# A change to a kernel

A Trainium2 kernel in raw Bass. Each change is traced through the code before it is run; then its result is given, and at the end why.

## The inputs

From the reference program:

~~~python
D_MODEL = 1024
BATCH = 1
SEQ = 512
DEPTH = 1
N_MIXERS = 2
POOL_EXPAND = 2
D_POOL = POOL_EXPAND * D_MODEL
POOL_WINDOWS = (2, 4, 8, 16)
N_POOL_GROUPS = len(POOL_WINDOWS)
POOL_GROUP = D_POOL // N_POOL_GROUPS
HEAD_DIM = 64
N_HEADS = D_MODEL // HEAD_DIM
N_KV = 4
HPG = N_HEADS // N_KV
D_ATT = N_HEADS * HEAD_DIM
D_KV = N_KV * HEAD_DIM
N_BRANCH = 3
CMP_BLOCK = 32
CMP_STRIDE = 16
CMP_HIDDEN = 4 * HEAD_DIM
SEL_BLOCK = 64
SEL_TOPN = 8
WINDOW = 256
Q_BLOCK = 64
NSA_SPLITS = (D_ATT, D_KV, D_KV, D_KV, D_KV, D_KV, D_KV, D_ATT, N_BRANCH * N_HEADS)
NSA_VALUE_SLOTS = (2, 4, 6)
D_NSA_IN = sum(NSA_SPLITS)
N_POOL_LAYERS = (DEPTH + N_MIXERS - 1) // N_MIXERS
N_NSA_LAYERS = DEPTH // N_MIXERS
DN_ALPHA = (2.0 * DEPTH) ** 0.25
DN_BETA = (8.0 * DEPTH) ** -0.25
LN_EPS = 1e-5
NEG_INF = -1e30
FORCE_SCORE = 1e9
CHUNK = 64
MIX_WIDTH = D_MODEL
CONV_W = MIX_WIDTH // 2
LRU_W = MIX_WIDTH - CONV_W
N_CONV_HEADS = 8
N_LRU_HEADS = 8
CONV_HD = CONV_W // N_CONV_HEADS
def setup_inputs(seed=0):
    out = dict(first_inputs(seed))
    for name, value in second_inputs(seed + 1).items():
        if name != "x":
            out[name + "_2"] = value
    return out
def setup_inputs(seed=0):
    import zlib
    import numpy as np
    out = dict(_drawn_inputs(seed))
    spreads = {}
    factors = {'pool_scale': 8.0,
     'norm1_g_2': 5.534,
     'conv_b_b_2': 3.409,
     'b_r_2': 21.672,
     'b_i_2': 8.0,
     'gn_a_2': 52.439,
     'gn_b_2': 59.463,
     'norm2_g_2': 25.721,
     'final_g_2': 25.55}
    for name, (base, spread) in spreads.items():
        noise = np.random.default_rng([zlib.crc32(name.encode()), seed]).standard_normal(out[name].shape)
        drawn = base * np.exp(spread * noise) if base else spread * noise
        out[name] = __import__('jax').numpy.asarray(drawn.astype(out[name].dtype))
    for name, factor in factors.items():
        out[name] = (out[name] * factor).astype(out[name].dtype)
    return out
~~~

## The kernel

This version passes the check below. Parts that the changes do not touch are left out, as marked.

~~~python
import concourse.bass as bass
from concourse import mybir
from contextlib import ExitStack
P = 128
T = 512
NT = T // P
DM = 1024
KD = DM // P
WINDOWS = (2, 4, 8, 16)
NG = len(WINDOWS)
GC = 4
PAD = 16
# ... lines 13 to 25 left out
LATE = dict(zip((*range(0, 4), *range(4, 80, 3), *range(92, 123, 2)),
                [(1, 0, n) for n in range(2, 6)] + [(2, 1, n) for n in range(6)] + [(1, 1, n) for n in range(6)]
                + [(1, half, n) for half in range(2) for n in (6, 7)] + [(2, 1, 6), (2, 1, 7)]
                + [(2, 0, n) for n in range(8)] + [(3, half, n) for half in range(2) for n in range(8)]))
# ... lines 30 to 37 left out
NIN = NG * 8
NWO = 16
NRES = 6
NSEQ = NIN + NWO - NRES
FIRST2 = NIN + NWO
NJ = 4
LAST = NJ - 1
NSPLIT = 5 * LAST + 2
REST = T - P
XR, GR, GCT, XA, GB = range(5)
# ... lines 48 to 53 stand in the diff
RING = 8
PLACES = (108, 116, 124, 132, 32, 148, 40, 48)
STEPS = NT * HEADS
REST_MEAN = 24
SLOTS = HEADS * TOPK
LN_EPS = 1e-5
EPS = 1e-6
ALPHA = 2.0 ** 0.25
LOWEST = -3.0e38
C_C, C_SCALE = 0, 8
C_CONVA, C_CONVB = 24, 36
C_CBB, C_BR, C_BI, C_LAM, C_GNA, C_GNB, NPAR = 52, 56, 60, 64, 68, 72, 76
def mixers_and_peer(nc, x, xT, par, ln_g, ln_b, w_in, w_grp, w_out, w_ada, b_ada, norm1, w_in2,
# ... lines 67 to 69 left out
    with ExitStack() as ctx:
        def sb(name, shape, dt=f32):
            return ctx.enter_context(nc.sbuf_tensor(name, shape, dt))
        def sem(name):
            return ctx.enter_context(nc.semaphore(name))
        XRES = (nc.sbuf_base + 31) // 32 * 32
        xres = sb("xres", [P, NT, DM])
        ADA = (nc.sbuf_base + 31) // 32 * 32
        ada = sb("ada", [P, 6, DM])
        LNW = (nc.sbuf_base + 31) // 32 * 32
        lnw = sb("lnw", [P, 2, DM])
        ident = sb("ident", [P, P])
# ... lines 82 to 88 left out
        stats = sb("stats", [P, 17])
# ... lines 90 to 95 left out
        def view(kb, n):
            at = int(kb * KB)
            return arena[:, at:at + n]
# ... lines 99 to 123 left out
        wres_hl = parts("wres_hl", 76, 4, DM)
        wres2_hl = parts("wres2_hl", 60, NRES - 4, DM)
        h1tmp = view(108, 2 * DM).rearrange("p (a f) -> p a f", a=2)
        junk1 = view(118.375, DM)
        h1T_hl = parts("h1T_hl", 0, KD, T)
        wout2 = view(60, KD * DM).rearrange("p (k f) -> p k f", k=KD)
        yT = view(92, 2 * NJ * T).rearrange("p (t k f) -> p t k f", t=NT, k=2 * NJ)
        tmp = [view(108 + 2.015625 * i, T + 4) for i in range(15)]
        xrp, cx, rt, iu, den, aa, om, hh, gg, gcs, vp, ya, sqa, sqb, rn = tmp
        sq_hi = nc.alloc_sbuf_tensor_at("sq_hi", [P, 2, T], f32r, offset=LNW)
        sq_lo = nc.alloc_sbuf_tensor_at("sq_lo", [P, 2, T], f32r, offset=LNW + DM * 4)
        bdr = view(140, NJ * P).rearrange("p (j f) -> p j f", j=NJ)
        bdi = view(142, NJ * P).rearrange("p (j f) -> p j f", j=NJ)
        xtmp = view(140, DM)
        w_last = {GCT: view(148, DM), XA: view(152, DM), GB: view(52, DM)}
        h1_first = view(56, KD * P).rearrange("p (k t) -> p k t", k=KD)
        h1_rest = view(40, KD * REST).rearrange("p (k t) -> p k t", k=KD)
        gc1 = sqa1 = lnw[:, 1, 640:640 + REST]
        vp1 = view(140, REST + 2)
        rn1 = view(140, REST)
        ya1 = view(142, REST)
# ... lines 145 to 150 stand in the diff
        cand = lnw[:, 1, 256:512].rearrange("p (a b) -> p a b", a=TOPK)
        gate, dots, acts = (lnw[:, 1, 512 + 32 * i:544 + 32 * i].rearrange("p (e n) -> p e n", e=2) for i in range(3))
        idxf = lnw[:, 1, 608:624]
# ... lines 154 to 159 stand in the diff
        h2next = junk2 = ada[:, 4, :]
        coef = stats[:, 4:6]
        fing = ada[:, 1, :]
        def slot(n):
            return view(PLACES[n % RING], 2 * DM)
        def hl_of(n):
            if NSEQ <= n < FIRST2:
                i = n - NSEQ
                return wres_hl[:, i, :, :] if i < 4 else wres2_hl[:, i - 4, :, :]
# ... lines 169 to 172 left out
        def raw_of(n):
            if NSEQ <= n < FIRST2:
                i = n - NSEQ
                return view((76 + 8 * i if i < 4 else 60 + 8 * (i - 4)) + 4, DM)
            r = n % WSLOTS
            if r < WSLOTS - 1:
                return view(32 + 8 * r + 4, DM)
            return lnw[:, 1, :] if n < NSEQ else view(152, DM)
# ... lines 181 to 193 left out
        topv = sb("topv", [P, 2, TOPK])
        topi = sb("topi", [P, 2, TOPK], u32)
# ... lines 196 to 206 left out
        ps = [ctx.enter_context(nc.psum_tensor(f"ps{i}", [P, T], f32)) for i in range(8)]
        par_in, bada_in, x_in, ln_in = map(sem, ("par_in", "bada_in", "x_in", "ln_in"))
        xT_in = [sem(f"xT_in{i}") for i in range(KD)]
# ... lines 210 to 220 left out
        bd_in, keys_in, wout2_in, fing_in = map(sem, ("bd_in", "keys_in", "wout2_in", "fing_in"))
# ... lines 222 to 225 left out
        u_ready = sem("u_ready")
# ... lines 227 to 238 left out
        lam_exp, lam_one, lam_ln, lrate_ready = map(sem, ("lam_exp", "lam_one", "lam_ln", "lrate_ready"))
        bd_zero = sem("bd_zero")
        last_in = {s: sem(f"last_in{s}") for s in (GCT, XA, GB)}
        h1_whole = sem("h1_whole")
# ... lines 243 to 245 left out
        xr_copied, gg_ready, gc_copied, sig_ready, sq_ready = map(
            sem, ("xr_copied", "gg_ready", "gc_copied", "sig_ready", "sq_ready"))
        sqhi_ready, sqlo_ready = sem("sqhi_ready"), sem("sqlo_ready")
        cx_ready, yb_ready, ya_ready, yT_ready = map(sem, ("cx_ready", "yb_ready", "ya_ready", "yT_ready"))
        v_ready = sem("v_ready")
        tanh_ready = sem("tanh_ready")
        om_ready, om_root = sem("om_ready"), sem("om_root")
        var_ready, row_ready, root_ready = sem("var_ready"), sem("row_ready"), sem("root_ready")
        late_sq = sem("late_sq")
        rn_ready = sem("rn_ready")
        h2n_ready = sem("h2n_ready")
        y2_mm, y2_read, h2_ready, h2_tr, h2T_ready = map(
            sem, ("y2_mm", "y2_read", "h2_ready", "h2_tr", "h2T_ready"))
        q_mm, q_copied, score_mm, score_ready = map(sem, ("q_mm", "q_copied", "score_mm", "score_ready"))
        arr = [sem(f"arr{r}") for r in range(RING)]
        slot_free = sem("slot_free")
        pool_go = sem("pool_go")
# ... lines 263 to 268 stand in the diff
        out_ready, out_stored = sem("out_ready"), sem("out_stored")
        inv_ready, last_scaled, low_half, high_half = map(sem, ("inv_ready", "last_scaled", "low_half", "high_half"))
        COLUMNS = {None: slice(0, T), 0: slice(0, P), 1: slice(P, T)}
        def root_of(n):
            return rn if n % 2 == 0 else den
        def query_out(h):
            return ps[6 + h % 2][:, 2 * NKEYS:2 * NKEYS + P]
        def score_out(h, c):
            return ps[6 + c][:, h % 2 * NKEYS:(h % 2 + 1) * NKEYS]
        block = ctx.enter_context(nc.Block())
        def row_on_all(row):
            return row.rearrange("(a n) -> a n", a=1).to_broadcast([P, DM])
        @block.sync
        def _(sp):
            def load_chunk(n):
# ... lines 284 to 288 left out
                if n < NIN:
                    src = w_in[n // 8, n % 8, :, :]
                elif n < FIRST2:
                    src = w_out[n - NIN, :, :]
                else:
                    src = w_in2[(n - FIRST2) // 5, (n - FIRST2) % 5, :, :]
                sp.dma_start(raw_of(n), src).then_inc(raw_arrival(n)[0], 16)
# ... lines 296 to 310 left out
            sp.dma_start(pars[:, :], par).then_inc(par_in, 16)
# ... lines 312 to 318 left out
            for t in range(NT):
                sp.dma_start(xres[:, t, :], x[t * P:(t + 1) * P, :]).then_inc(x_in, 16)
# ... lines 321 to 326 left out
            sp.dma_start(lnw[:, 0, :], row_on_all(ln_g)).then_inc(ln_in, 16)
            sp.dma_start(lnw[:, 1, :], row_on_all(ln_b)).then_inc(ln_in, 16)
# ... lines 329 to 339 left out
            sp.dma_start(keys.rearrange("p h n -> p (h n)"), keysT).then_inc(keys_in, 16)
# ... lines 341 to 346 left out
            for s, after in ((GB, 5 * LAST - 1), (GCT, 5 * LAST), (XA, 5 * LAST)):
                sp.wait_ge(w_mm, mm_count(FIRST2 + after))
                sp.dma_start(w_last[s], w_in2[LAST, s, :, :]).then_inc(last_in[s], 16)
            sp.wait_ge(w_mm, mm_count(FIRST2 + NSPLIT - 1))
            sp.wait_ge(h1_whole, 3)
            for n, h in enumerate((0, 2)):
                c = slice(h * DM, (HEADS if n else 2) * DM)
                sp.dma_start(wq.rearrange("p h k f -> p (h k f)")[:, c], w_q[:, c]).then_inc(wq_in[n], 16)
            sp.wait_ge(out_ready, 2 * NT - 2)
            sp.wait_ge(arr[RING - 1], 16 * (STEPS * TOPK // RING))
            sp.dma_start(out[0:(NT - 1) * P, :].rearrange("(t p) f -> p t f", p=P),
                         xres[:, 0:NT - 1, :]).then_inc(out_stored, 16)
# ... lines 359 to 362 left out
        def _(pool):
            nc.gpsimd.memset(ident[:, :], 0.0).then_inc(consts, 1)
# ... lines 365 to 381 left out
            nc.gpsimd.memset(ada[:, :, :], 0.0).then_inc(ada_zero, 1)
# ... lines 383 to 385 left out
            pool.wait_ge(x_hi, KD)
# ... lines 387 to 411 left out
        def _(pe):
            mm = nc.tensor.matmul
# ... lines 414 to 417 left out
            def chunk_mm(dst, w, x_hl, x_ready=None, halves=None):
                for k in range(KD):
# ... lines 420 to 425 left out
                    if halves is not None and k % (KD // 2) == 0:
                        pe.wait_ge(halves, 2 * NT - 1 + k // (KD // 2))
                    c = slice(k * P, (k + 1) * P)
                    last = split_mm(dst[:, :], (w[:, 0, c], w[:, 1, c]), (x_hl[:, k, 0, :], x_hl[:, k, 1, :]),
                                    k == 0, k == KD - 1)
                last.then_inc(w_mm, 1)
# ... lines 432 to 434 left out
            def sum_ada(p):
# ... lines 436 to 442 left out
                mm(ada_bank(p)[:, :], lhsT=ones, rhs=ada_part(p), start=True, stop=True).then_inc(acc_mm, 1)
            for g in range(NG):
# ... lines 445 to 452 left out
                for d in range(GC):
                    for c in range(GC):
# ... lines 455 to 457 left out
                        last = split_mm(ps[d][:, :], (wgrp_hi[:, c, f], wgrp_lo[:, c, f]),
                                        (pooled_hi[:, c, :], pooled_lo[:, c, :]), c == 0, c == GC - 1)
                    last.then_inc(grp_mm, 1)
            def wout_mm(c, t, first, final):
                bank = ps[4 * (c // 8) + t]
                w = hl_of(NIN + c)
                for i in range(2):
                    k, f = 2 * (c % 8) + i, slice(i * T, (i + 1) * T)
                    tok = slice(t * P, (t + 1) * P)
                    last = split_mm(bank[:, :], (yin_hi[:, k, tok], yin_lo[:, k, tok]), (w[:, 0, f], w[:, 1, f]),
                                    first and i == 0, final and i == 1)
                return last
            for c in range(NWO - NRES):
# ... lines 471 to 479 left out
                for t in range(NT):
                    if c == 0:
                        pe.wait_ge(yin_ready, NKP - NT + t + 1)
                    last = wout_mm(c, t, c % 8 == 0, c == 7)
                last.then_inc(w_mm, 1)
            def transpose_h1(t):
                for b in range(2):
                    pe.wait_ge(h1_ready, 2 * t + b + 1)
                    for k in range(4 * b, 4 * b + 4):
                        last = nc.tensor.transpose(ps[4 * b + t][:, (k % 4) * P:(k % 4 + 1) * P],
                                                   h1tmp[:, t % 2, k * P:(k + 1) * P], ident[:, :])
                    last.then_inc(h1_tr, 1)
            for t in range(NT):
                for c in range(NWO - NRES, NWO):
                    if t == 0:
                        pe.wait_ge(lo_ready, NIN + c + 1)
                    last = wout_mm(c, t, False, c == NWO - 1)
                    if t >= 2 and c == NWO - NRES:
                        transpose_h1(t - 2)
                last.then_inc(yout_mm, 1)
# ... lines 500 to 507 left out
            def head_means(n):
                pe.wait_ge(vconsts, 1)
                pe.wait_ge(sq_ready, n + 1)
                if n >= 2:
                    pe.wait_ge(rn_ready, n - 1)
# ... lines 513 to 522 left out
            def last_mm(s, h1, ks):
                for k in ks:
                    part = mm(ps[s][:, 0:h1.shape[-1]], lhsT=w_last[s][:, k * P:(k + 1) * P], rhs=h1[:, k, :],
                              start=k == 0, stop=k == KD - 1)
                if ks[-1] == KD - 1:
                    part.then_inc(w_mm, 1)
            read_by = {XR: xr_copied, GR: gg_ready, GCT: gc_copied, XA: v_ready, GB: ya_ready}
            for j in range(NJ):
                for s in range(5):
                    n = FIRST2 + 5 * j + s
                    if j == LAST and s >= GCT:
                        pe.wait_ge(last_in[s], 16)
                        pe.wait_ge(h1_whole, 1)
# ... lines 536 to 549 left out
                    if s == GR:
                        pe.wait_ge(bd_in, 64)
                        pe.wait_ge(cx_ready, j + 1)
                        if j:
                            pe.wait_ge(rn_ready, 2 * j)
                        else:
                            pe.wait_ge(ada_scaled, 4)
                        mm(ps[5][:, :], lhsT=bdr[:, j, :], rhs=cx[:, 0:T], start=True, stop=True).then_inc(gates_mm, 1)
                        mm(ps[6][:, :], lhsT=bdi[:, j, :], rhs=cx[:, 0:T], start=True, stop=True).then_inc(gates_mm, 1)
            def wout2_mm(t, half, n):
                bank = ps[Y2_BANK[t] + half]
                k = W_OUT2_ORDER[n]
                last = mm(bank[:, :], lhsT=yT[:, t, k, :], rhs=wout2[:, k, half * T:(half + 1) * T],
                          start=n == 0, stop=n == KD - 1)
                if n == KD - 1:
                    last.then_inc(y2_mm, 1)
            pe.sem_inc(slot_free, RING - 3)
            pe.wait_ge(yT_ready, 2 * NJ - 2)
# ... lines 568 to 571 left out
            pe.wait_ge(gg_ready, NJ)
            for n in range(2):
                wout2_mm(0, 1, n)
            head_means(2 * NJ - 2)
            head_means(2 * NJ - 1)
            for n in range(2, 6):
                wout2_mm(0, 1, n)
            pe.wait_ge(yT_ready, 2 * NJ)
            for half in range(2):
# ... lines 581 to 589 stand in the diff
                                               src[:, k * P:(k + 1) * P], ident[:, :])
                last.then_inc(h2_tr, 1)
            def query(h, dst):
                for k in range(KD):
                    last = mm(dst, lhsT=wq[:, h % HEADS, k, :],
                              rhs=h2T[:, k, :], start=(k == 0), stop=(k == KD - 1))
                last.then_inc(q_mm, 1)
            def score(h):
                for c in range(2):
                    r = slice(DKH * c, DKH * c + DKH)
# ... lines 600 to 626 stand in the diff
            pe.wait_ge(ya_ready, NJ)
            last_mm(GB, h1_rest, range(2))
            pe.wait_ge(w_mm, NSEQ + 5 * NJ + 2)
            pe.sem_inc(slot_free, 1)
            last_mm(GB, h1_rest, range(2, KD))
            pe.wait_ge(score_ready, 4)
            pe.wait_ge(wq_in[1], 16)
            query(2, query_out(2))
            pe.wait_ge(w_mm, NSEQ + 5 * NJ + 3)
            pe.sem_inc(slot_free, 2)
            pe.wait_ge(gc_copied, NJ + 1)
# ... lines 638 to 640 left out
            def expert_step(t, e, later=False):
                h = e + 2
                for n in range(TOPK):
                    pe.wait_ge(diag_ready, t * (HEADS * TOPK) + TOPK * e + n + 1)
                    for half in range(2):
                        last = mm(ps[half][:, :], lhsT=diag[:, n % RING, :],
                                  rhs=slot(n)[:, DM + half * T:DM + (half + 1) * T],
                                  start=(e == 0 and n == 0), stop=(e == HEADS - 1 and n == TOPK - 1))
                        if e == HEADS - 1 and n == TOPK - 1 and half == 0:
                            last.then_inc(tile_mm, 1)
                    last.then_inc(slot_free, 1)
                    if n == 1 and not (later and e == 0):
                        if h == HEADS:
                            pe.wait_ge(h2T_ready, 2 * t + 4)
                        pe.wait_ge(score_ready, 2 * HEADS * t + 2 * h)
# ... lines 656 to 659 left out
                    if n == 6 and h == HEADS - 1 and later:
                        pe.wait_ge(h2_ready, 3)
# ... lines 662 to 666 left out
                    if later and TOPK * e + n in LATE:
# ... lines 668 to 670 left out
                        if product == (1, 1, 0):
                            pe.wait_ge(v_ready, NJ + 1)
                        if product == (1, 0, 6):
                            pe.wait_ge(yT_ready, 2 * NJ + 2)
                        if product == (2, 0, 0):
                            pe.wait_ge(rn_ready, 2 * NJ + 2)
                        if product == (3, 0, 0):
                            pe.wait_ge(h2T_ready, 4)
                        wout2_mm(*product)
                    if later and TOPK * e + n == REST_MEAN:
                        pe.wait_ge(sq_ready, 2 * NJ + 1)
                        mm(ps[4][:, 0:REST], lhsT=headmean, rhs=sqa1, start=True, stop=True).then_inc(norm_mm, 1)
# ... lines 683 to 690 left out
        def _(act):
            def hi_part(n):
                act.wait_ge(*raw_arrival(n))
                nc.scalar.copy(hl_of(n)[:, 0, :], raw_of(n)).then_inc(hi_ready, 1)
            act.addr_align(FETCH, offset=ACT_SLOT)
            act.wait_ge(first_in, 16)
            nc.scalar.copy(hl_of(0)[:, 0, 0:T], raw_of(0)[:, 0:T]).then_inc(first_hi, 1)
            for k in range(KD):
                if k == 3:
                    act.wait_ge(*raw_arrival(0))
                    nc.scalar.copy(hl_of(0)[:, 0, T:], raw_of(0)[:, T:]).then_inc(hi_ready, 1)
                act.wait_ge(xT_in[max(k // 2 * 2, min(k, 1))], 16)
                nc.scalar.copy(xT_hl[:, k, 0, :], xT_s[:, k, :]).then_inc(x_hi, 1)
            hi_part(1)
            act.wait_ge(par_in, 16)
            nc.scalar.activation(cact[:, :], pars[:, C_C:C_C + KD], ACT.Silu).then_inc(cact_ready, 1)
            act.wait_ge(vconsts, 1)
            def grp_hi_parts(g, *chunks):
                for c in chunks:
# ... lines 710 to 712 left out
                    nc.scalar.copy(wgrp_hi[:, c, :], wgrp[:, c, :]).then_inc(grp_hi, 1)
                    act.wait_ge(m_ready, GC * g + c + 1)
                    nc.scalar.copy(pooled_hi[:, c, :], pooled[:, c, :]).then_inc(grp_hi, 1)
            for g in range(NG):
                for s in range(GC):
# ... lines 718 to 721 left out
                    nc.scalar.copy(upad[:, s, PAD:], ps[s][:, :]).then_inc(u_ready, 1)
# ... lines 723 to 728 left out
                for s in range(GC):
# ... lines 730 to 738 left out
                    if g == 2 and s < SPLIT_SUMS:
                        act.wait_ge(ada_acc, 2 * s + 2)
                        nc.scalar.copy(ada_hi[:, s, :], ada_part(s)).then_inc(adahi_ready, 1)
            def yin_hi_part(c):
                act.wait_ge(yin_ready, c + 1)
                nc.scalar.copy(yin_hi[:, c, :], yin[:, c, :]).then_inc(yin_hi_ready, 1)
# ... lines 745 to 749 left out
            def copy_ada(p, nth):
                act.wait_ge(acc_mm, nth)
                nc.scalar.copy(ada_part(p), ada_bank(p)[:, :]).then_inc(ada_copied, 1)
# ... lines 753 to 757 left out
            def root_of_squares(row, junk, nth):
# ... lines 759 to 761 left out
                nc.scalar.activation(stats[:, 14:15], stats[:, 14:15], ACT.Sqrt, scale=1.0 / DM,
                                     bias=stats[:, 15:16]).then_inc(root_ready, 1)
# ... lines 764 to 769 left out
            for t in range(NT):
                act.wait_ge(var_ready, t + 1)
                nc.scalar.activation(stats[:, 13:14], stats[:, 13:14], ACT.Sqrt,
                                     bias=stats[:, 16:17]).then_inc(root_ready, 1)
# ... lines 774 to 786 left out
            def head_root(n, part=None):
                c = COLUMNS[part]
                act.wait_ge(norm_mm, n + 1 if part != 1 else 2 * NJ + 1)
                if n >= 2:
                    act.wait_ge(yT_ready, n - 1)
                nc.scalar.activation(root_of(n)[:, c], ps[7 - n % 2][:, c], ACT.Sqrt,
                                     bias=stats[:, 15:16]).then_inc(rn_ready, 1)
# ... lines 794 to 796 left out
            def gelu_gate(j):
                if j:
                    act.wait_ge(yT_ready, 2 * j - 1)
                nc.scalar.activation(gg[:, 0:T], ps[GR][:, :], ACT.Gelu).then_inc(gg_ready, 1)
            for j in range(NJ):
                act.wait_ge(w_mm, NSEQ + 5 * j + XR + 1)
                nc.scalar.copy(xrp[:, 3:3 + T], ps[XR][:, :]).then_inc(xr_copied, 1)
# ... lines 804 to 820 left out
                act.wait_ge(w_mm, NSEQ + 5 * j + GCT + 1)
                ca = slice(0, P if j == LAST else T)
                nc.scalar.copy(gcs[:, ca], ps[GCT][:, ca]).then_inc(gc_copied, 1)
# ... lines 824 to 834 left out
                nc.scalar.activation(sqb[:, 0:T], gg[:, 0:T], ACT.Square).then_inc(sq_ready, 1)
                if j < LAST:
                    nc.scalar.activation(sq_hi[:, 0, :], gg[:, 0:T], ACT.Square).then_inc(sqhi_ready, 1)
# ... lines 838 to 847 left out
            def copy_h2T(nth, bank):
                act.wait_ge(h2_tr, nth)
                for b in range(2):
                    nc.scalar.copy(h2T[:, 4 * b:4 * b + 4, :],
                                   ps[bank + b][:, :].rearrange("p (k f) -> p k f", k=4)).then_inc(h2T_ready, 1)
            def copy_q(h, src, nth):
                act.wait_ge(q_mm, nth)
                nc.scalar.copy(qT[:, h % 2, :], src).then_inc(q_copied, 1)
            def copy_score(h):
                act.wait_ge(score_mm, h + 1)
                for c in range(2):
                    nc.scalar.copy(cur[:, c, :], score_out(h, c)).then_inc(score_ready, 1)
            def square_half(row, half, nth, junk=junk2):
                if nth is not None:
                    act.wait_ge(row_ready, nth)
                c = slice(half * T, (half + 1) * T)
                nc.scalar.activation(junk[:, c], row[:, c], ACT.Square, accum_out=stats[:, 13 + half:14 + half])
                act.drain()
                if half == 0:
                    nc.scalar.activation(stats[:, 12:13], stats[:, 13:14], ACT.Identity, scale=1.0 / DM,
                                         bias=stats[:, 15:16])
            def root_of_halves():
# ... lines 870 to 887 stand in the diff
            late_rows = {55: 1, 85: 2, 129: 3}
            late_roots = {56: (1, 1)}
            def rest_square():
                act.wait_ge(ya_ready, NJ + 1)
                nc.scalar.activation(sqa1, ya1, ACT.Square).then_inc(sq_ready, 1)
            def rest_root():
                act.wait_ge(norm_mm, 2 * NJ + 2)
                act.wait_ge(ya_ready, NJ + 1)
                nc.scalar.activation(rn1, ps[4][:, 0:REST], ACT.Sqrt, bias=stats[:, 15:16]).then_inc(rn_ready, 1)
            def copy_h2_ahead(row):
                nc.scalar.copy(h2next, row).then_inc(h2n_ready, 1)
            def late_square(t):
                act.wait_ge(row_ready, NT + 2 + t)
                nc.scalar.activation(xtmp, xres[:, t, :], ACT.Square, accum_out=stats[:, t - 1:t]).then_inc(late_sq, 1)
            def late_root(low, high):
                act.drain()
                nc.scalar.activation(stats[:, low - 1:high], stats[:, low - 1:high], ACT.Sqrt, scale=1.0 / DM,
                                     bias=stats[:, 15:16]).then_inc(root_ready, high - low + 1)
            def act_step(step, parity):
                for n in range(TOPK):
# ... lines 908 to 932 left out
                    if n == 7:
                        act.wait_ge(score_mm, step + 3)
                        for c in range(2):
                            nc.scalar.copy(cur[:, c, :], score_out(parity, c)).then_inc(score_ready, 1)
                    if (parity, n) == (1, 2):
                        with act.If_eq(copied, 16):
                            act.wait_ge(h2_tr, tile + 1)
                            act.sem_inc(act_go, 1)
                            act.wait_ge(h2_ready, 5)
# ... lines 942 to 980 left out
            nc.scalar.activation(lastb[:, T:], lastb[:, T:], ACT.Copy, scale=stats[:, 14:15]).then_inc(high_half, 1)
# ... lines 982 to 984 left out
        def _(dve):
            tt, ts, stt = nc.vector.tensor_tensor, nc.vector.tensor_scalar, nc.vector.scalar_tensor_tensor
# ... lines 987 to 1030 left out
            def ada_half(b):
# ... lines 1032 to 1035 left out
                for k in range(ADA_K):
                    w, ck = adaring[:, b % ADA_RING, k, :], cact[:, ADA_K * (b % 2) + k:ADA_K * (b % 2) + k + 1]
                    dve.drain()
                    last = stt(dst, w, ck, dst, ALU.mult, ALU.add)
                last.then_inc(ada_acc, 1)
            def ada_scale(p, nth, norm):
                dve.wait_ge(acc_mm, nth)
                c = slice(p % 2 * ADA_W, (p % 2 + 1) * ADA_W)
                stt(ada_part(p), ada_bank(p)[:, :], 1.0, norm[:, c], ALU.add, ALU.mult).then_inc(ada_scaled, 1)
            def window(g, s):
                w = WINDOWS[g]
                dve.wait_ge(u_ready, GC * g + s + 1)
                dve.drain()
                src, shift = upad[:, s, :], 1
                for i in range(g + 1):
# ... lines 1051 to 1053 left out
                    src, shift = dst, 2 * shift
# ... lines 1055 to 1065 left out
            def split_grp(g, c):
                for n, (dst, src, hi) in enumerate(((wgrp_lo, wgrp, wgrp_hi), (pooled_lo, pooled, pooled_hi))):
                    dve.wait_ge(grp_hi, 2 * GC * g + 2 * c + n + 1)
                    last = tt(dst[:, c, :], src[:, c, :], hi[:, c, :].bitcast(f32), ALU.subtract)
                last.then_inc(grp_lo, 1)
# ... lines 1071 to 1130 left out
            def first_half(t):
                row = xres[:, t, 0:T]
# ... lines 1133 to 1154 left out
            for t in range(NT):
                dve.wait_ge(yout_mm, t + 1)
                row, h1 = xres[:, t, :], h1tmp[:, t % 2, :]
# ... lines 1158 to 1166 left out
                stt(row, row, stats[:, 13:14], lnw[:, 1, :], ALU.mult, ALU.add).then_inc(row_ready, 1)
# ... lines 1168 to 1172 left out
                for b in range(2):
                    c = slice(b * T, (b + 1) * T)
                    stt(h1[:, c], h1[:, c], stats[:, 14:15], ada[:, 0, c], ALU.mult, ALU.add).then_inc(h1_ready, 1)
# ... lines 1176 to 1186 left out
            def par(col, j):
                return pars[:, col + j:col + j + 1]
            def head_norm(n, part=None):
                j, c = n // 2, COLUMNS[part]
                tiles = slice(c.start // P, c.stop // P)
                y, gn, k = (gg, C_GNB, NJ + j) if n % 2 == 0 else (ya, C_GNA, j)
                dve.wait_ge(rn_ready, n + 1 if part != 1 else n + 3)
                r = root_of(n)[:, c]
                nc.vector.reciprocal(r, r)
# ... lines 1196 to 1201 stand in the diff
            def whole(dst, ks, tok):
                tt(dst[:, ks, :], h1T_hl[:, ks, 0, tok].bitcast(f32), h1T_hl[:, ks, 1, tok].bitcast(f32),
                   ALU.add).then_inc(h1_whole, 1)
            def first_h2():
                row, hrow = xres[:, 0, :], h2[:, 0, :]
                for half in range(2):
                    c = slice(half * T, (half + 1) * T)
                    dve.wait_ge(y2_mm, half + 1)
# ... lines 1210 to 1222 stand in the diff
                tt(sq_lo[:, n % 2, :], (sqb if n % 2 == 0 else sqa)[:, 0:T], sq_hi[:, n % 2, :].bitcast(f32),
                   ALU.subtract).then_inc(sqlo_ready, 1)
            for j in range(NJ):
                if j:
                    next_lo(5 * j + 2)
                    square_lo(2 * j - 2)
                    square_lo(2 * j - 1)
                dve.wait_ge(xr_copied, j + 1)
                w = C_CONVB + 4 * j
                c = cx[:, 0:T]
                ts(c, xrp[:, 0:T], pars[:, w:w + 1], par(C_CBB, j), ALU.mult, ALU.add)
                for k in range(1, 4):
                    dve.drain()
                    last = stt(c, xrp[:, k:k + T], pars[:, w + k:w + k + 1], c, ALU.mult, ALU.add)
                last.then_inc(cx_ready, 1)
                next_lo(5 * j + 3)
                if j:
                    head_norm(2 * j - 2)
                    head_norm(2 * j - 1)
                if j == 1:
                    whole(h1_first, slice(0, KD), slice(0, P))
# ... lines 1244 to 1252 left out
                dve.wait_ge(w_mm, NSEQ + 5 * j + XA + 1)
                dve.wait_ge(gc_copied, j + 1)
                n = P if j == LAST else T
                tt(vp[:, 2:2 + n], gcs[:, 0:n], ps[XA][:, 0:n], ALU.mult).then_inc(v_ready, 1)
                dve.drain()
                if j == LAST:
# ... lines 1259 to 1262 left out
                for k in range(1, 3):
                    dve.drain()
                    stt(ca, vp[:, k:k + n], pars[:, w + k:w + k + 1], ca, ALU.mult, ALU.add)
# ... lines 1266 to 1268 left out
                dve.drain()
                nc.vector.tensor_tensor_scan(h, a, u, 0.0, ALU.mult, ALU.add)
                dve.drain()
                dve.wait_ge(gg_ready, j + 1)
                tt(y, y, h, ALU.mult).then_inc(yb_ready, 1)
                dve.wait_ge(w_mm, NSEQ + 5 * j + GB + 1)
                tt(ca, ca, ps[GB][:, 0:n], ALU.mult).then_inc(ya_ready, 1)
            whole(h1_rest, slice(0, 4), slice(P, T))
            head_norm(2 * NJ - 2, 0)
# ... lines 1278 to 1284 stand in the diff
                    half = 1 - piece if t == 2 else piece
                    c = slice(half * T, (half + 1) * T)
                    if t > 1 and piece == 0:
                        dve.wait_ge(late_sq, t - 1)
                    dve.wait_ge(y2_mm, 2 * t + piece + 1)
                    last = tt(xtmp[:, c], ps[Y2_BANK[t] + half][:, :], ada[:, 2, c], ALU.mult)
                    if piece == 1:
                        last.then_inc(y2_read, 1)
                if piece == 2:
                    dve.drain()
                    tt(row, row, xtmp, ALU.add).then_inc(row_ready, 1)
                if piece == 3:
                    dve.drain()
                    tt(hrow, row, ada[:, 4, :], ALU.mult)
                if piece == 4:
                    if t < 3:
                        low, high = ((0, 1), (1, 3))[t - 1]
                        dve.wait_ge(root_ready, 2 * NT + 1 + high)
                        nc.vector.reciprocal(stats[:, low:high], stats[:, low:high])
                    dve.drain()
                    stt(hrow, hrow, stats[:, t - 1:t], ada[:, 3, :], ALU.mult, ALU.add).then_inc(h2_ready, 1)
            def rest_piece(piece):
                w = C_CONVA + 3 * LAST
                if piece == 0:
                    dve.wait_ge(gc_copied, NJ + 1)
                    dve.wait_ge(w_mm, NSEQ + 5 * NJ + 2)
                    nc.vector.tensor_copy(vp1[:, 0:2], vtail[:, :])
                    tt(vp1[:, 2:2 + REST], gc1, ps[XA][:, 0:REST], ALU.mult).then_inc(v_ready, 1)
# ... lines 1313 to 1323 left out
                if piece == 5:
                    dve.wait_ge(rn_ready, 2 * NJ + 2)
                    nc.vector.reciprocal(rn1, rn1)
                if piece == 6:
                    dve.drain()
                    stt(yT[:, 1:NT, LAST, :], ya1.rearrange("p (t f) -> p t f", f=P), par(C_GNA, LAST),
                        rn1.rearrange("p (t f) -> p t f", f=P), ALU.mult, ALU.mult).then_inc(yT_ready, 1)
            cf = cand.rearrange("p a b -> p (a b)")
            def key_piece(c, piece):
                row = cur[:, c, :]
# ... lines 1334 to 1368 left out
            def index_piece(piece, to):
                dve.drain()
                if piece == 0:
                    tt(hot, abf[:, :, :].unsqueeze(3).to_broadcast([P, TOPK, 2, TOPK]),
                       iota16[:, :].unsqueeze(1).unsqueeze(1).to_broadcast([P, TOPK, 2, TOPK]), ALU.is_equal)
                if piece == 1:
                    tt(hot, hot, topf[:, :, :].unsqueeze(1).to_broadcast([P, TOPK, 2, TOPK]), ALU.mult)
# ... lines 1376 to 1384 left out
                dve.drain()
            def pick(r, onehot, n, to):
                tt(onehot, abf[:, r, :].unsqueeze(3).to_broadcast([P, EIGHT, 2, n]),
                   iota16[:, 0:n].unsqueeze(1).unsqueeze(1).to_broadcast([P, EIGHT, 2, n]), ALU.is_equal)
                dve.drain()
                tt(onehot, onehot, topf[:, :, 0:n].unsqueeze(1).to_broadcast([P, EIGHT, 2, n]), ALU.mult)
                dve.drain()
                nc.vector.tensor_reduce(idxf[:, r], onehot.rearrange("p k c a -> p k (c a)"), AX.X, ALU.add)
                dve.drain()
# ... lines 1394 to 1404 stand in the diff
                stt(left, topi[:, 0, 0:1], float(NKEYS), topi[:, 1, 1:2], ALU.mult, ALU.add)
                stt(right, topi[:, 0, 1:2], float(NKEYS), topi[:, 1, 0:1], ALU.mult, ALU.add)
                tt(up, topv[:, 0, 0:1], topv[:, 1, 1:2], ALU.add)
                dve.drain()
                tt(right, right, left, ALU.subtract)
# ... lines 1410 to 1415 stand in the diff
                nc.vector.max(best[:, low], grid)
                for c in range(2):
                    ts(topf[:, c, low], topi[:, c, low], float(NKEYS) if c == 0 else 1.0, None, ALU.mult)
                dve.drain()
                nc.vector.max_index(bpos[:, low], best[:, low], grid)
                dve.drain()
                positions(low, 3)
                pick(low, hot8, EIGHT, slice(2, EIGHT))
            def next_eight():
# ... lines 1425 to 1431 stand in the diff
                dve.drain()
                for c in range(2):
                    nc.vector.max_index(topi[:, c, high], topv[:, c, high], left[c])
                tt(cand, topv[:, 0, :].unsqueeze(2).to_broadcast([P, TOPK, TOPK]),
                   topv[:, 1:2, :].to_broadcast([P, TOPK, TOPK]), ALU.add)
                dve.drain()
                for c in range(2):
                    ts(topf[:, c, high], topi[:, c, high], float(NKEYS) if c == 0 else 1.0, None, ALU.mult)
                pair_piece(2)
# ... lines 1441 to 1466 left out
            def output(t, piece):
                c = slice(piece % 2 * T, (piece % 2 + 1) * T)
                if piece < 2:
# ... lines 1470 to 1473 left out
                    tt(outb[:, c], ps[piece][:, :], ada[:, 5, c], ALU.mult).then_inc(tile_read, 1)
                elif piece < 4:
                    dve.drain()
                    last = tt(outb[:, c], outb[:, c], xres[:, t, c], ALU.add)
                    if piece == 3 or isinstance(t, int):
                        last.then_inc(row_ready, 1)
                else:
# ... lines 1481 to 1483 left out
                    stt(xres[:, t, c], outb[:, c], stats[:, 14:15], fing[:, c], ALU.mult, ALU.mult).then_inc(out_ready, 1)
# ... lines 1485 to 1490 left out
            def two_steps(s0):
                for e in range(2):
                    step = s0 + e
                    for n in range(TOPK):
# ... lines 1495 to 1499 left out
                        if e == 0 and n < 4:
                            with dve.If_eq(pairs, 0):
                                if n == 0:
                                    dve.wait_ge(score_ready, 4)
# ... lines 1504 to 1520 left out
                        if n == 9:
                            dve.wait_ge(score_ready, 2 * step + 6)
# ... lines 1523 to 1540 left out
            with dve.Fori(0, STEPS // 2, 1) as i:
# ... lines 1542 to 1551 left out
                done = dve.snap(before, min_val=0, max_val=NT - 1)
# ... lines 1553 to 1558 left out
            nc.vector.reciprocal(stats[:, 14:15], stats[:, 14:15]).then_inc(inv_ready, 1)
            dve.drain()
            stt(lastb[:, 0:T], outb[:, 0:T], stats[:, 14:15], fing[:, 0:T], ALU.mult, ALU.mult).then_inc(low_half, 1)
# ... lines 1562 to 1610 left out
~~~

## The check

Each version is built for the chip and then run in the instruction-level simulator with its race detector on. The run must end, and the outputs must be finite and agree with the reference within bounds. A version can fail by a data race, a semaphore race, a deadlock, NaN or inf, wrong values, a read of memory that it has not written, or a refusal by the build. The simulator fills memory that was never written with NaN and refuses most reads of bytes that still belong to an earlier tile.

## Change 1, to the kernel above

~~~diff
--- before.py
+++ after.py
@@ -48,6 +48,7 @@
 HEADS = 8
 TOPK = 16
 EIGHT = 8
+QUARTER = 32
 FOUND = (0, 1, 2, EIGHT)
 NKEYS = 128
 DKH = 64
@@ -145,6 +146,7 @@
         wq = view(0, KD * DM).rearrange("p (h k f) -> p h k f", h=HEADS, k=KD)
         outb = view(76, DM)
         lastb = view(80, DM)
+        raw = view(108, DM)
         diag = view(56, RING * P).rearrange("p (r f) -> p r f", r=RING)
         h2 = view(92, NT * DM).rearrange("p (t f) -> p t f", t=NT)
         cur = lnw[:, 1, 0:2 * NKEYS].rearrange("p (c n) -> p c n", c=2)
@@ -154,6 +156,7 @@
         keys = view(144, HEADS * NKEYS).rearrange("p (h n) -> p h n", h=HEADS)
         h2T = lnw[:, 0, :].rearrange("p (k f) -> p k f", k=KD)
         qT = ada[:, 0, 0:2 * P].rearrange("p (a t) -> p a t", a=2)
+        shiftT = lnw[:, 1, 0:KD * QUARTER].rearrange("p (k f) -> p k f", k=KD)
         hot = ada[:, 0, 256:768].rearrange("p (k c a) -> p k c a", k=TOPK, c=2)
         rest = ada[:, 0, 768:1024]
         hot8 = ada[:, 0, 256:384].rearrange("p (k c a) -> p k c a", k=EIGHT, c=2)
@@ -263,6 +266,9 @@
         vec_go = sem("vec_go")
         act_go = sem("act_go")
         half_tr = sem("half_tr")
+        raw_ready, raw_tr, rawT_ready = sem("raw_ready"), sem("raw_tr"), sem("rawT_ready")
+        shift_tr, shiftT_ready, qs_mm, qs_copied = map(sem, ("shift_tr", "shiftT_ready", "qs_mm", "qs_copied"))
+        cur_read, shift_mm, shift_ready = map(sem, ("cur_read", "shift_mm", "shift_ready"))
         best_ready, half_tanh, idx_ready = map(sem, ("best_ready", "half_tanh", "idx_ready"))
         dots_done, diag_ready = sem("dots_done"), sem("diag_ready")
         tile_mm, tile_read = sem("tile_mm"), sem("tile_read")
@@ -581,9 +587,6 @@
                 for n in range(6, 8):
                     wout2_mm(0, half, n)
             mm(ps[7][:, P:T], lhsT=headmean, rhs=sqb[:, P:T], start=True, stop=True).then_inc(norm_mm, 1)
-            pe.wait_ge(gc_copied, NJ)
-            pe.wait_ge(h1_whole, 3)
-            last_mm(GCT, h1_rest, range(6))
             def transpose_h2(src, bank):
                 for k in range(KD):
                     last = nc.tensor.transpose(ps[bank + k // 4][:, (k % 4) * P:(k % 4 + 1) * P],
@@ -600,27 +603,54 @@
                     last = mm(score_out(h, c), lhsT=qT[r, h % 2, :], rhs=keys[r, h % HEADS, :],
                               start=True, stop=True)
                 last.then_inc(score_mm, 1)
-            for b in range(2):
-                pe.wait_ge(h2_ready, b + 1)
-                for k in range(4 * b, 4 * b + 4):
-                    last = nc.tensor.transpose(ps[b][:, (k % 4) * P:(k % 4 + 1) * P],
-                                               h2[:, 0, k * P:(k + 1) * P], ident[:, :])
-                last.then_inc(half_tr if b == 0 else h2_tr, 1)
+            def transpose_first(src, half):
+                for k in range(4 * half, 4 * half + 4):
+                    last = nc.tensor.transpose(ps[half][:, (k % 4) * P:(k % 4 + 1) * P],
+                                               src[:, k * P:(k + 1) * P], ident[:, :])
+                return last
+            def shift_out(c):
+                return ps[1 if c else 5][:, 2 * NKEYS:3 * NKEYS]
+            for k in range(KD):
+                last = nc.tensor.transpose(ps[5][:, k * QUARTER:(k + 1) * QUARTER],
+                                           ada[0:QUARTER, 3, k * P:(k + 1) * P], ident[0:QUARTER, 0:QUARTER])
+            last.then_inc(shift_tr, 1)
+            pe.wait_ge(raw_ready, 1)
+            transpose_first(raw, 0).then_inc(raw_tr, 1)
+            pe.wait_ge(gc_copied, NJ)
+            pe.wait_ge(h1_whole, 3)
+            last_mm(GCT, h1_rest, range(1))
             pe.wait_ge(wq_in[0], 16)
+            pe.wait_ge(shiftT_ready, 1)
+            for k in range(KD):
+                last = mm(ps[6][:, 3 * P:3 * P + QUARTER], lhsT=wq[:, 0, k, :], rhs=shiftT[:, k, :],
+                          start=(k == 0), stop=(k == KD - 1))
+            last.then_inc(qs_mm, 1)
+            pe.wait_ge(raw_ready, 2)
+            transpose_first(raw, 1).then_inc(raw_tr, 1)
             pe.wait_ge(keys_in, 16)
             for k in range(KD):
                 if k % 4 == 0:
-                    pe.wait_ge(h2T_ready, k // 4 + 1)
+                    pe.wait_ge(rawT_ready, k // 4 + 1)
                 last = mm(ps[0][:, 0:P], lhsT=wq[:, 0, k, :], rhs=h2T[:, k, :], start=(k == 0), stop=(k == KD - 1))
             last.then_inc(q_mm, 1)
-            last_mm(GCT, h1_rest, range(6, 7))
+            pe.wait_ge(qs_copied, 1)
+            for c in range(2):
+                r = slice(DKH * c, DKH * c + DKH)
+                last = mm(shift_out(c), lhsT=qT[r, 1, :], rhs=keys[r, 0, :], start=True, stop=True)
+            last.then_inc(shift_mm, 1)
             pe.wait_ge(q_copied, 1)
             pe.wait_ge(rn_ready, 2 * NJ + 1)
             score(0)
-            last_mm(GCT, h1_rest, range(7, KD))
+            last_mm(GCT, h1_rest, range(1, KD))
+            pe.wait_ge(shift_ready, 2)
+            for b in range(2):
+                pe.wait_ge(h2_ready, b + 1)
+                transpose_first(h2[:, 0, :], b).then_inc((half_tr, h2_tr)[b], 1)
+            pe.wait_ge(v_ready, NJ)
+            last_mm(XA, h1_rest, range(2))
+            pe.wait_ge(h2T_ready, 2)
             query(1, ps[1][:, 0:P])
-            pe.wait_ge(v_ready, NJ)
-            last_mm(XA, h1_rest, range(KD))
+            last_mm(XA, h1_rest, range(2, KD))
             pe.wait_ge(q_copied, 2)
             pe.wait_ge(score_ready, 2)
             score(1)
@@ -870,18 +900,32 @@
                 act.drain()
                 nc.scalar.activation(stats[:, 14:15], stats[:, 14:15], ACT.Sqrt, scale=1.0 / DM,
                                      bias=stats[:, 12:13]).then_inc(root_ready, 1)
-            for half in range(2):
-                square_half(xres[:, 0, :], half, NT + 1 + half, xtmp)
+            def copy_first(half, done):
+                nc.scalar.copy(h2T[:, 4 * half:4 * half + 4, :],
+                               ps[half][:, :].rearrange("p (k f) -> p k f", k=4)).then_inc(done, 1)
+            square_half(xres[:, 0, :], 0, NT + 1, xtmp)
+            act.wait_ge(shift_tr, 1)
+            nc.scalar.copy(shiftT, ps[5][:, 0:KD * QUARTER].rearrange("p (k f) -> p k f", k=KD)).then_inc(shiftT_ready, 1)
+            act.wait_ge(raw_tr, 1)
+            copy_first(0, rawT_ready)
+            square_half(xres[:, 0, :], 1, NT + 2, xtmp)
             root_of_halves()
+            act.wait_ge(raw_tr, 2)
+            copy_first(1, rawT_ready)
+            act.wait_ge(qs_mm, 1)
+            nc.scalar.copy(qT[:, 1, :], ps[6][:, 3 * P:3 * P + 1].to_broadcast([P, P])).then_inc(qs_copied, 1)
             head_root(2 * NJ - 2, 1)
+            copy_q(0, ps[0][:, 0:P], 1)
+            act.wait_ge(shift_mm, 1)
+            for c in range(2):
+                nc.scalar.copy(cur[:, c, :], ps[1 if c else 5][:, 2 * NKEYS:3 * NKEYS]).then_inc(shift_ready, 1)
             for b in range(2):
                 act.wait_ge(*((half_tr, 1), (h2_tr, 1))[b])
-                nc.scalar.copy(h2T[:, 4 * b:4 * b + 4, :],
-                               ps[b][:, :].rearrange("p (k f) -> p k f", k=4)).then_inc(h2T_ready, 1)
-            copy_q(0, ps[0][:, 0:P], 1)
+                copy_first(b, h2T_ready)
             act.wait_ge(w_mm, NSEQ + 5 * NJ + 1)
             nc.scalar.copy(gc1, ps[GCT][:, 0:REST]).then_inc(gc_copied, 1)
             copy_q(1, ps[1][:, 0:P], 2)
+            act.wait_ge(cur_read, 2)
             copy_score(1)
             act.wait_ge(best_ready, 1)
             nc.scalar.activation(best[:, :], best[:, :], ACT.Tanh, scale=0.5).then_inc(half_tanh, 1)
@@ -1196,6 +1240,13 @@
                 dve.drain()
                 stt(yT[:, tiles, k, :], y[:, c].rearrange("p (t f) -> p t f", f=P), par(gn, j),
                     r.rearrange("p (t f) -> p t f", f=P), ALU.mult, ALU.mult).then_inc(yT_ready, 1)
+            def rest_inverse(c):
+                dve.wait_ge(rn_ready, 2 * NJ + 1)
+                nc.vector.reciprocal(rn[:, c], rn[:, c])
+            def rest_scale():
+                dve.drain()
+                stt(yT[:, 1:NT, 2 * NJ - 1, :], gg[:, P:T].rearrange("p (t f) -> p t f", f=P), par(C_GNB, LAST),
+                    rn[:, P:T].rearrange("p (t f) -> p t f", f=P), ALU.mult, ALU.mult).then_inc(yT_ready, 1)
             def next_lo(i):
                 if i < NSPLIT:
                     lo_part(FIRST2 + i)
@@ -1210,13 +1261,13 @@
                     last = tt(xtmp[:, c], ps[half][:, :], ada[:, 2, c], ALU.mult)
                     dve.drain()
                     tt(row[:, c], row[:, c], xtmp[:, c], ALU.add).then_inc(row_ready, 1)
+                    dve.drain()
+                    tt(raw[:, c], row[:, c], ada[:, 4, c], ALU.mult).then_inc(raw_ready, 1)
                 last.then_inc(y2_read, 1)
-                dve.drain()
-                tt(hrow, row, ada[:, 4, :], ALU.mult)
                 inverse_root(14, 2 * NT + 1)
                 for half in range(2):
                     c = slice(half * T, (half + 1) * T)
-                    stt(hrow[:, c], hrow[:, c], stats[:, 14:15], ada[:, 3, c], ALU.mult, ALU.add).then_inc(h2_ready, 1)
+                    stt(hrow[:, c], raw[:, c], stats[:, 14:15], ada[:, 3, c], ALU.mult, ALU.add).then_inc(h2_ready, 1)
             def square_lo(n):
                 dve.wait_ge(sq_ready, n + 1)
                 dve.wait_ge(sqhi_ready, n + 1)
@@ -1278,7 +1329,7 @@
             head_norm(2 * NJ - 1, 0)
             whole(h1_rest, slice(4, KD), slice(P, T))
             first_h2()
-            head_norm(2 * NJ - 2, 1)
+            rest_inverse(slice(P, 2 * P))
             def h2_piece(t, piece):
                 row, hrow = xres[:, t, :], h2[:, t, :]
                 if piece < 2:
@@ -1394,11 +1445,15 @@
                 nc.vector.tensor_copy(idx[:, 0, to], idxf[:, to]).then_inc(idx_ready, 1)
             def first_eight():
                 low, grid = slice(0, EIGHT), cf[:, 0:EIGHT * EIGHT]
+                dve.wait_ge(shift_ready, 2)
                 for c in range(2):
-                    nc.vector.max(topv[:, c, low], score_out(0, c))
+                    stt(cur[:, c, :], score_out(0, c), stats[:, 14:15], cur[:, c, :], ALU.mult, ALU.add).then_inc(score_ready, 1)
                 dve.drain()
                 for c in range(2):
-                    nc.vector.max_index(topi[:, c, low], topv[:, c, low], score_out(0, c))
+                    nc.vector.max(topv[:, c, low], cur[:, c, :])
+                dve.drain()
+                for c in range(2):
+                    nc.vector.max_index(topi[:, c, low], topv[:, c, low], cur[:, c, :])
                 dve.drain()
                 stt(idx[:, 0, 0:1], topi[:, 0, 0:1], float(NKEYS), topi[:, 1, 0:1], ALU.mult, ALU.add).then_inc(idx_ready, 1)
                 up, left, right, turn = (tanhs[:, 0, n:n + 1] for n in range(4))
@@ -1410,6 +1465,8 @@
                 stt(turn, topv[:, 0, 1:2], topv[:, 1, 0:1], up, ALU.add, ALU.is_gt)
                 dve.drain()
                 stt(idx[:, 0, 1:2], right, turn, left, ALU.mult, ALU.add).then_inc(idx_ready, 1)
+                rest_inverse(slice(2 * P, T))
+                rest_scale()
                 tt(grid.rearrange("p (a b) -> p a b", a=EIGHT), topv[:, 0, low].unsqueeze(2).to_broadcast([P, EIGHT, EIGHT]),
                    topv[:, 1:2, low].to_broadcast([P, EIGHT, EIGHT]), ALU.add)
                 dve.drain()
@@ -1425,7 +1482,7 @@
                 low, high = slice(0, EIGHT), slice(EIGHT, TOPK)
                 left = [rest[:, c * NKEYS:(c + 1) * NKEYS] for c in range(2)]
                 for c in range(2):
-                    nc.vector.match_replace(left[c], topv[:, c, low], score_out(0, c), LOWEST).then_inc(score_ready, 1)
+                    nc.vector.match_replace(left[c], topv[:, c, low], cur[:, c, :], LOWEST).then_inc(cur_read, 1)
                 dve.drain()
                 for c in range(2):
                     nc.vector.max(topv[:, c, high], left[c])
~~~

### Trace

1. Hunks in order.
- QUARTER=32 is added.
- `raw = view(108, DM)` covers arena 108..112 KB.
- `shiftT` is lnw[:,1,0:256], the same bytes as `cur`.
- Ten semaphores are added.
- PE: the GCT rest is split into range(1) and range(1,KD). Shift transposes go to ps[5], raw transposes to ps[0] and ps[1], qs to ps[6][:,384:416], and shift scores to ps[5] and ps[1], columns 256:384. The h2 transposes and query(1) move later, and the XA rest is split.
- ACT: shiftT, rawT, the qs broadcast and the shift scores into cur are added, with a `cur_read` wait.
- DVE: head_norm(6,1) becomes rest_inverse/rest_scale, raw is written per half, first_eight forms cur with stt, and next_eight reads cur.

2. Algebra. Formerly h2 = row*ada4*inv + ada3, and score = (h2·wq)·keys. Now `stt(cur, score_out(0,c), stats[:,14:15], cur, mult, add)` gives inv*score(raw) + score(shift). Score outputs have tokens on partitions, so the per-partition scalar inv is the right axis. copy_q is a plain copy, so linearity holds. Only tile 0, head 0 is treated so; query(1) still uses the real h2.

3. Shift path shapes. in_ ada[0:32,3,128 cols] with identity [32,32] gives [128,32] at ps[5][:,32k:32k+32]. k=0 fills 0:32, k=4 fills 128:160, k=7 fills 224:256. shiftT is [128,8,32], every column equal, provided ada row 3 is equal on all partitions; it is the result of an `lhsT=ones` matmul. qs is [128,32] at ps[6][:,384:416]; column 384 is broadcast into qT[:,1,:] as [P,P]. The shift score is then [tokens,128] with equal rows. c=0 and c=1 are different row tiles (0 and 64) but write banks 5 and 1, so the Trainium skill's PSUM page, which forbids two row tiles on one bank at once, is met.

4. Is ada row 3 written before PE reads it? The copies come from ACT's copy_ada, placed ahead of ACT's j loop; PE has waited `gg_ready, NJ`, which a later ACT instruction increments, and ACT is a strict FIFO. The exact copy_ada calls are left out.

5. raw bytes. 108..112 are xrp (108..110.016) and cx (110.016..112.03). The last reader of cx on PE is the gates matmul for j=3, whose results feed ACT and then the DVE scan before this point. The xrp reads are the DVE convolution. raw half 0 is written while PE may still read yT row 0 for half 1; yT is at 92..108, so there is no overlap. hrow at 92..96 is written after `y2_mm` 2.

6. Does a gather overwrite raw? Slot 0 is 108..116 and needs idx_ready 1. That stt follows on DVE both hrow stts, and follows score(0), which depends on q, rawT and both raw transposes. The reads are finished.

7. rest_scale now runs after idx_ready 1 and 2. Can slots 0 and 1 (108..124) hit its operands? gg is temp 8: 108+16.125 = 124.125 KB. rn is temp 14: 108+28.219 = 136.219. Both are outside 108..124. Slots 2 and 3 (124..140) would hit them, but FOUND=(0,1,2,8) ties them to the third idx_ready, issued by `positions/pick` after rest_scale and several drains. Closed by those addresses; the pool lines that wait are left out.

8. rn itself: rest_inverse(128:256) waits rn_ready 9, and rest_inverse(256:512) comes later. Together they invert P:T once each. rest_scale drains first, then writes yT[:,1:4,7,:], equal to head_norm's k=NJ+3=7. It makes the same ninth yT_ready increment, only later. The printed later waiter needs 2*NJ+2, and DVE reaches rest_scale without needing any PE product of tile 1.

9. Bank 0. DVE reads y2 half 0, drains, then increments raw_ready 1; PE transposes into it; ACT copies on raw_tr 1. PE's q matmul at k=0 waits rawT_ready 1 and at k=4 waits 2. The h2 transposes into bank 0 come after q_copied 1. Bank 1: raw_ready 2, ACT copy, then the shift score follows rawT_ready 2. `pe.wait_ge(shift_ready, 2)` precedes the h2 transposes, and query(1) waits h2T_ready 2.

10. Banks 5, 6 and 7. Bank 5: gates are read by ACT long before; after shift_tr PE uses banks 0 and 2 until shiftT_ready. Bank 6: the norm of n=7 part 0 was consumed (yT_ready 8); qs is written, ACT reads it, and meanwhile PE touches banks 1 and 0 until `qs_copied`. Bank 7: ACT head_root(6,1) reads P:T, and score(0) waits rn_ready 9. DVE's stts read 6 and 7; score(1) waits score_ready 2, now given by those stts, and later DVE reads use cur. So no collision arises from the early release.

11. cur/shiftT bytes. sq_lo overlaps them, but its last PE reader precedes shift_tr in PE order, and matmuls complete in order. ACT overwrites shiftT with shift scores after shift_mm, which is after the qs matmul. DVE waits shift_ready 2. ACT copy_score(1) overwrites cur only after cur_read 2, from match_replace. h2T is refilled after half_tr, behind the q matmul. qT[:,1] is refilled after q_mm 2, behind the shift matmuls.

12. Deadlock search. ACT order: row_ready, shift_tr, raw_tr 1, row_ready, root, raw_tr 2, qs_mm, head_root, q_mm 1, shift_mm, half_tr. PE order: shift_tr, raw_ready 1, raw_tr 1, gc_copied and h1_whole 3, wq_in, shiftT_ready, qs, raw_ready 2, raw_tr 2, rawT, q_mm, qs_copied, shift_mm, q_copied, rn_ready, score(0), shift_ready, h2. raw_tr 2 needs shiftT_ready, which ACT gives before it waits raw_tr 2. DVE gives raw_ready 1 and 2 without ACT, then waits for root, then rn_ready 9. shift_mm needs qs_copied only. h1_whole 3 precedes first_h2. No cycle appears. The cur_read wait falls before ACT's best_ready wait; the old score(1) already needed next_eight's increment before ACT got there, so that order of dependencies is the same.

13. Counts. score_ready gains 2 in first_eight and loses 2 in next_eight, then ACT makes 4. w_mm still rises GCT, then XA, then GB; the split last_mm calls increment only when ks ends at 7, and start is only at k=0. Banks 2 and 3 see no other group between the pieces. h2T_ready keeps its count because the raw copies use rawT_ready.

14. Legality. stt has one PSUM input and one SBUF input, and stats is a pointer scalar. ACT reads PSUM with a step of 0. Operands start at partitions 0 or 64. hrow's read of raw follows inverse_root, as the old hrow did; its body is left out. stats[:,14] is not rewritten by printed ACT work before first_eight.

15. Weighing. The riskiest access is the late read of gg and rn after the first gathers are released, closed by gg's start at 124.125 KB, just past slot 1. Residual risk lies in omitted pool waits and rounding that could flip a close top-k pick. The forecast is a pass.

Verdict before the run: it passes the check (chance of passing: 80 in 100).

### Result

The version passed the check.

## Why change 1 passed

A near version failed with a data race:

~~~text
PsumBankConflict: PSUM bank conflict (core 0): DVE READ(ps0) and the earlier PE WRITE(ps0) both use PSUM bank 0, partitions 0-31, and nothing orders them: the earlier instruction is PE instruction #1885 and engine DVE is only synchronized with PE instructions through #1870.
Prior Instruction I-2699 :  PE Matmult out=[dt.float32@ps0_set+384:[[512, 128], [1, 128]]] in=[dt.float32@ident_set:[[128, 128], [1, 128]], dt.float32@arena_set+23936:[[39936, 128], [1, 128]]] start_tensor_calc=True stop_tensor_calc=True is_transpose=True tile_size=(128, 128) tile_position=(0, 0)  update:S[u0_tr]++1
[cut]
~~~

From that version to this one (the hunks that bear on the fault; 6 others are left out):

~~~diff
--- before.py
+++ after.py
@@ -266,5 +267,5 @@
         act_go = sem("act_go")
         half_tr = sem("half_tr")
-        u_ready, u_tr, uT_ready = sem("u0_ready"), sem("u0_tr"), sem("u0T_ready")
+        raw_ready, raw_tr, rawT_ready = sem("raw_ready"), sem("raw_tr"), sem("rawT_ready")
         shift_tr, shiftT_ready, qs_mm, qs_copied = map(sem, ("shift_tr", "shiftT_ready", "qs_mm", "qs_copied"))
         cur_read, shift_mm, shift_ready = map(sem, ("cur_read", "shift_mm", "shift_ready"))
@@ -603,17 +604,17 @@
                               start=True, stop=True)
                 last.then_inc(score_mm, 1)
-            def transpose_first(half):
+            def transpose_first(src, half):
                 for k in range(4 * half, 4 * half + 4):
                     last = nc.tensor.transpose(ps[half][:, (k % 4) * P:(k % 4 + 1) * P],
-                                               h2[:, 0, k * P:(k + 1) * P], ident[:, :])
+                                               src[:, k * P:(k + 1) * P], ident[:, :])
                 return last
             def shift_out(c):
-                return ps[5][:, 2 * NKEYS + c * NKEYS:2 * NKEYS + (c + 1) * NKEYS]
+                return ps[1 if c else 5][:, 2 * NKEYS:3 * NKEYS]
             for k in range(KD):
                 last = nc.tensor.transpose(ps[5][:, k * QUARTER:(k + 1) * QUARTER],
                                            ada[0:QUARTER, 3, k * P:(k + 1) * P], ident[0:QUARTER, 0:QUARTER])
             last.then_inc(shift_tr, 1)
-            pe.wait_ge(u_ready, 1)
-            transpose_first(0).then_inc(u_tr, 1)
+            pe.wait_ge(raw_ready, 1)
+            transpose_first(raw, 0).then_inc(raw_tr, 1)
             pe.wait_ge(gc_copied, NJ)
             pe.wait_ge(h1_whole, 3)
@@ -1260,11 +1263,10 @@
                     tt(row[:, c], row[:, c], xtmp[:, c], ALU.add).then_inc(row_ready, 1)
                     dve.drain()
-                    tt(hrow[:, c], row[:, c], ada[:, 4, c], ALU.mult).then_inc(u_ready, 1)
+                    tt(raw[:, c], row[:, c], ada[:, 4, c], ALU.mult).then_inc(raw_ready, 1)
                 last.then_inc(y2_read, 1)
                 inverse_root(14, 2 * NT + 1)
-                dve.wait_ge(u_tr, 2)
                 for half in range(2):
                     c = slice(half * T, (half + 1) * T)
-                    stt(hrow[:, c], hrow[:, c], stats[:, 14:15], ada[:, 3, c], ALU.mult, ALU.add).then_inc(h2_ready, 1)
+                    stt(hrow[:, c], raw[:, c], stats[:, 14:15], ada[:, 3, c], ALU.mult, ALU.add).then_inc(h2_ready, 1)
             def square_lo(n):
                 dve.wait_ge(sq_ready, n + 1)
~~~

The tightest place is bank 0. DVE reads the y2 product there in `tt(xtmp[:, c], ps[half][:, :], ada[:, 2, c], ALU.mult)`, and PE then transposes into it. This version orders the two by `.then_inc(raw_ready, 1)`, after the read and drains, and `pe.wait_ge(raw_ready, 1)`, on a semaphore that nothing else increments.

The near version wrote `u_ready, u_tr, uT_ready = sem("u0_ready")...`. The kernel already had `u_ready = sem("u_ready")`, used by `nc.scalar.copy(upad[:, s, PAD:], ps[s][:, :]).then_inc(u_ready, 1)` and `dve.wait_ge(u_ready, GC * g + s + 1)`. The assignment rebinds that Python name before the engine bodies run, so the 16 pooling increments land on u0_ready. PE's waits for 1 and 2 were met long before y2, and `transpose_first(0)` could write bank 0 under the DVE read.

The message names a PE transpose that updates `u0_tr`, writes ps0+384 and reads arena+23936, which is `h2[:, 0, 384:512]`: k=3, the last of half 0. It does not print the DVE instruction. The half-0 y2 read is likely, because later DVE work stands behind `dve.wait_ge(u_tr, 2)`.

The rule is from the message and the PSUM page: two engines on one bank and quadrant must be ordered.

The trace in hindsight. The forecast was right. Step 9 decided it: DVE reads half 0, drains, increments raw_ready, and only then does PE transpose. It did not ask whether the semaphore names were already in use, though raw_ready has only the two new increments. Recounts agree: ten semaphores, gg at 124.125 KB, rn at 136.219 KB, the ninth yT_ready. Steps 6 and 7 rested on left-out pool waits, step 4 on left-out copy_ada calls, and step 14 on the left-out body of inverse_root. The pass settles, for the simulator, those orders and the top-k rounding doubt of step 15; it settles nothing for the chip.

To carry over. When a change adds semaphores to a kernel built from closures, check that no new Python name rebinds one used by earlier code. A wait on a shared name can be met by the old increments.
